# A change to a kernel

A Trainium2 kernel in Tile. Each change is traced through the code before it is run; then its result is given, and at the end why.

## The reference

~~~python
import jax, jax.numpy as jnp
from jax import lax
import numpy as np
D_MODEL = 1024
BATCH = 1
SEQ = 512
DEPTH = 1
CHUNK = 64
Q_BLOCK = 128
N_META = 16
SB_HEADS = 8
SB_HEAD_DIM = 64
GLA_HEADS = 4
GLA_HEAD_DK = 128
GLA_HEAD_DV = 256
GATE_RANK = 16
GATE_TAU = 16.0
D_FF = 2816
CONV_W = 3
N_BRANCHES = 2
EPS = 1e-6
SB_WIDTH = SB_HEADS * SB_HEAD_DIM
GLA_K_WIDTH = GLA_HEADS * GLA_HEAD_DK
GLA_V_WIDTH = GLA_HEADS * GLA_HEAD_DV
IN_WIDTHS = (SB_WIDTH, SB_WIDTH, SB_WIDTH, GLA_K_WIDTH, GLA_K_WIDTH, GLA_V_WIDTH, GLA_V_WIDTH, GATE_RANK, N_BRANCHES * D_MODEL)
IN_TOTAL = 3 * SB_WIDTH + 2 * GLA_K_WIDTH + 2 * GLA_V_WIDTH + GATE_RANK + N_BRANCHES * D_MODEL
kernel_name = "hybrid_stickbreak_gla_convffn_block"
def _rmsnorm(x, g):
    xf = x.astype(jnp.float32)
    y = xf * lax.rsqrt(jnp.mean(xf * xf, axis=-1, keepdims=True) + EPS)
    return (y * g.astype(jnp.float32)).astype(x.dtype)
def _split_cols(a, widths):
    outs, start = [], 0
    for w in widths:
        outs.append(a[..., start:start + w])
        start += w
    return outs
def _heads(a, n_heads):
    b, l, _ = a.shape
    return a.reshape(b, l, n_heads, -1).transpose(0, 2, 1, 3)
def _stick_breaking(q, k, v):
    b, h, lp, dh = q.shape
    nb = lp // Q_BLOCK
    scale = dh ** -0.5
    kpos = jnp.arange(lp)
    qb = q.reshape(b, h, nb, Q_BLOCK, dh).transpose(2, 0, 1, 3, 4)
    def block(args):
        qi, i = args
        z = jnp.einsum('bhqd,bhkd->bhqk', qi, k).astype(jnp.float32) * scale
        qpos = i * Q_BLOCK + jnp.arange(Q_BLOCK)
        strict = kpos[None, :] < qpos[:, None]
        u = jnp.where(strict, jax.nn.log_sigmoid(-z), 0.0)
        tail = lax.cumsum(u, axis=3, reverse=True) - u
        w = jnp.where(strict, jnp.exp(jax.nn.log_sigmoid(z) + tail), 0.0)
        return jnp.einsum('bhqk,bhkd->bhqd', w.astype(v.dtype), v)
    out = lax.map(block, (qb, jnp.arange(nb)))
    return out.transpose(1, 2, 0, 3, 4).reshape(b, h, lp, dh)
def _gla(q, k, v, g):
    b, h, lp, dk = q.shape
    dv = v.shape[-1]
    nc = lp // CHUNK
    def to_chunks(a):
        return a.reshape(b, h, nc, CHUNK, a.shape[-1]).transpose(2, 0, 1, 3, 4)
    qc, kc, vc, gc = to_chunks(q), to_chunks(k), to_chunks(v), to_chunks(g)
    causal = jnp.tril(jnp.ones((CHUNK, CHUNK), dtype=bool))
    def step(state, inp):
        qi, ki, vi, gi = inp
        cum = jnp.cumsum(gi, axis=2)
        diff = cum[:, :, :, None, :] - cum[:, :, None, :, :]
        decay = jnp.exp(jnp.where(causal[None, None, :, :, None], diff, -jnp.inf))
        att = jnp.einsum('bhtd,bhsd,bhtsd->bhts', qi, ki, decay)
        o = jnp.einsum('bhts,bhsv->bhtv', att, vi) + jnp.einsum('bhtd,bhdv->bhtv', qi * jnp.exp(cum), state)
        last = cum[:, :, -1:, :]
        state = jnp.exp(last[:, :, 0, :])[..., None] * state + jnp.einsum('bhsd,bhsv->bhdv', ki * jnp.exp(last - cum), vi)
        return state, o
    state0 = jnp.zeros((b, h, dk, dv), jnp.float32)
    _, oc = lax.scan(step, state0, (qc, kc, vc, gc))
    return oc.transpose(1, 2, 0, 3, 4).reshape(b, h, lp, dv)
def _causal_dwconv(a, w, bias):
    a_p = jnp.pad(a, ((0, 0), (CONV_W - 1, 0), (0, 0)))
    y = lax.conv_general_dilated(a_p, w[:, None, :].astype(a.dtype), window_strides=(1,), padding='VALID',
                                 dimension_numbers=('NWC', 'WIO', 'NWC'), feature_group_count=a.shape[-1])
    return y + bias.astype(a.dtype)
def setup_inputs(seed: int = 0) -> dict:
    key = jax.random.key(seed)
    ks = jax.random.split(key, 20)
    f32 = jnp.float32
    def nrm(k, shape, scale):
        return jax.random.normal(k, shape, f32) * scale
    def gain(k, n):
        return 1.0 + 0.02 * jax.random.normal(k, (DEPTH, n), f32)
    return {
        "x": nrm(ks[0], (BATCH, SEQ, D_MODEL), 1.0),
        "meta_tokens": nrm(ks[1], (N_META, D_MODEL), 1.0),
        "norm_mix_pre": gain(ks[2], D_MODEL),
        "w_in": nrm(ks[3], (DEPTH, D_MODEL, IN_TOTAL), D_MODEL ** -0.5),
        "w_gk_up": nrm(ks[4], (DEPTH, GATE_RANK, GLA_K_WIDTH), GATE_RANK ** -0.5),
        "b_gk": nrm(ks[5], (DEPTH, GLA_K_WIDTH), 0.1),
        "gla_head_norm": gain(ks[6], GLA_HEAD_DV),
        "w_sb_out": nrm(ks[7], (DEPTH, SB_WIDTH, D_MODEL), SB_WIDTH ** -0.5),
        "w_gla_out": nrm(ks[8], (DEPTH, GLA_V_WIDTH, D_MODEL), GLA_V_WIDTH ** -0.5),
        "w_o": nrm(ks[9], (DEPTH, D_MODEL, D_MODEL), D_MODEL ** -0.5),
        "norm_mix_post": gain(ks[10], D_MODEL),
        "norm_ffn_pre": gain(ks[11], D_MODEL),
        "w_ffn_up": nrm(ks[12], (DEPTH, D_MODEL, D_FF), D_MODEL ** -0.5),
        "w_ffn_gate": nrm(ks[13], (DEPTH, D_MODEL, D_FF), D_MODEL ** -0.5),
        "conv_w": nrm(ks[14], (DEPTH, CONV_W, D_FF), CONV_W ** -0.5),
        "conv_b": nrm(ks[15], (DEPTH, D_FF), 0.02),
        "w_ffn_down": nrm(ks[16], (DEPTH, D_FF, D_MODEL), D_FF ** -0.5),
        "norm_ffn_post": gain(ks[17], D_MODEL),
    }
def reference(x, meta_tokens, norm_mix_pre, w_in, w_gk_up, b_gk, gla_head_norm, w_sb_out, w_gla_out, w_o,
              norm_mix_post, norm_ffn_pre, w_ffn_up, w_ffn_gate, conv_w, conv_b, w_ffn_down, norm_ffn_post):
    b, s, _ = x.shape
    L = s + N_META
    Lp = -(-L // Q_BLOCK) * Q_BLOCK
    meta = jnp.broadcast_to(meta_tokens[None].astype(x.dtype), (b, N_META, D_MODEL))
    h = jnp.concatenate([meta, x], axis=1)
    for l in range(DEPTH):
        hn = _rmsnorm(h, norm_mix_pre[l])
        hn_p = jnp.pad(hn, ((0, 0), (0, Lp - L), (0, 0)))
        proj = hn_p @ w_in[l]
        sb_q, sb_k, sb_v, g_q, g_k, g_v, g_r, g_lr, merge = _split_cols(proj, IN_WIDTHS)
        sb = _stick_breaking(_heads(sb_q, SB_HEADS), _heads(sb_k, SB_HEADS), _heads(sb_v, SB_HEADS))
        sb = sb.transpose(0, 2, 1, 3).reshape(b, Lp, SB_WIDTH)[:, :L]
        glog = jax.nn.log_sigmoid((g_lr @ w_gk_up[l] + b_gk[l]).astype(jnp.float32)) / GATE_TAU
        gq = _heads(g_q, GLA_HEADS).astype(jnp.float32) * (GLA_HEAD_DK ** -0.5)
        gk = _heads(g_k, GLA_HEADS).astype(jnp.float32)
        gv = _heads(g_v, GLA_HEADS).astype(jnp.float32)
        o = _gla(gq, gk, gv, _heads(glog, GLA_HEADS))
        o = _rmsnorm(o, gla_head_norm[l])
        o = o.transpose(0, 2, 1, 3).reshape(b, Lp, GLA_V_WIDTH)[:, :L].astype(h.dtype)
        o = o * jax.nn.silu(g_r[:, :L])
        gates = jax.nn.sigmoid(merge[:, :L])
        gate_sb, gate_gla = gates[..., :D_MODEL], gates[..., D_MODEL:]
        mix = (gate_sb * (sb @ w_sb_out[l]) + gate_gla * (o @ w_gla_out[l])) @ w_o[l]
        h = h + _rmsnorm(mix, norm_mix_post[l])
        hn = _rmsnorm(h, norm_ffn_pre[l])
        up = hn @ w_ffn_up[l]
        act = jax.nn.gelu(_causal_dwconv(up, conv_w[l], conv_b[l]), approximate=True)
        ffn = (act * (hn @ w_ffn_gate[l])) @ w_ffn_down[l]
        h = h + _rmsnorm(ffn, norm_ffn_post[l])
    return h[:, N_META:]
_drawn_inputs = setup_inputs
def setup_inputs(seed=0):
    import zlib
    import numpy as np
    out = dict(_drawn_inputs(seed))
    spreads = {}
    factors = {'gla_head_norm': 4.892,
     'norm_mix_post': 3.547,
     'norm_ffn_pre': 3.407,
     'conv_b': 4.79,
     'norm_ffn_post': 4.973}
    for name, (base, spread) in spreads.items():
        noise = np.random.default_rng([zlib.crc32(name.encode()), seed]).standard_normal(out[name].shape)
        drawn = base * np.exp(spread * noise) if base else spread * noise
        out[name] = __import__('jax').numpy.asarray(drawn.astype(out[name].dtype))
    for name, factor in factors.items():
        out[name] = (out[name] * factor).astype(out[name].dtype)
    return out
~~~

## The kernel

This version passes the check below. Parts that the changes do not touch are left out, as marked.

~~~python
import math
from contextlib import ExitStack
import concourse.bass as bass
import concourse.tile as tile
from concourse import mybir
from concourse.masks import make_identity
from concourse._compat import with_exitstack
F32 = mybir.dt.float32
F32R = mybir.dt.float32r
I32 = mybir.dt.int32
AF = mybir.ActivationFunctionType
ALU = mybir.AluOpType
PSUM = bass.MemoryType.PSUM
P = 128
D = 1024
KT = D // P
NM = 16
SEQ = 512
T = NM + SEQ
# ... lines 20 to 25 stand in the diff
FF = 2816
FT = FF // P
EPS = 1e-6
SET_LN_EXP = 6
C_SBQ, C_SBK, C_SBV = 0, 512, 1024
C_GQ, C_GK, C_GV, C_GR, C_LR = 1536, 2048, 2560, 3584, 4608
C_MSB, C_MGLA = 4624, 5648
CHUNKS = [(0, 128), (128, 128), (256, 128), (384, 128), (512, 16)]
LEVELS = (64, 32, 16, 8, 4, 2, 1)
@with_exitstack
def block_kernel(ctx: ExitStack, tc: tile.TileContext, x, meta_tokens, norm_mix_pre, w_in, w_gk_up, b_gk,
                 gla_head_norm, w_sb_out, w_gla_out, w_o, norm_mix_post, norm_ffn_pre, w_ffn_up,
                 w_ffn_gate, conv_w, conv_b, w_ffn_down, norm_ffn_post, out):
    nc = tc.nc
    pe, act, dve, pool, sp = nc.tensor, nc.scalar, nc.vector, nc.gpsimd, nc.sync
    x = x[0]
    out = out[0]
    w_in, w_gk_up, w_sb_out, w_gla_out, w_o = w_in[0], w_gk_up[0], w_sb_out[0], w_gla_out[0], w_o[0]
    w_up, w_gate, w_down = w_ffn_up[0], w_ffn_gate[0], w_ffn_down[0]
    conv_w = conv_w[0]
    psm = ctx.enter_context(tc.tile_pool(name="psm", bufs=2, space=PSUM))
    pss = ctx.enter_context(tc.tile_pool(name="pss", bufs=4, space=PSUM))
    cst = ctx.enter_context(tc.tile_pool(name="cst", bufs=1))
    wp = ctx.enter_context(tc.tile_pool(name="wp", bufs=3))
    def mmt(name):
        return psm.tile([P, 1024], F32, tag="mm", name=name)
    def pst(name):
# ... lines 53 to 59 stand in the diff
        if hi_out is None:
# ... lines 61 to 94 stand in the diff
        dve.tensor_tensor(out=lo, in0=src, in1=f32(hi), op=ALU.subtract)
    def split_v(hi, lo, src):
        dve.tensor_copy(hi, src)
        dve.tensor_tensor(out=lo, in0=src, in1=f32(hi), op=ALU.subtract)
    def tables(n):
        return act.add_instruction(mybir.InstLoadActFuncSet(
            act_func_set_id=n, name=nc.get_next_instruction_name(), engine=mybir.EngineType.Activation, ins=[], outs=[]))
    def sigmoid(pl, x, m, nm, bufs=1):
        e = pl.tile(list(x.shape), F32, tag="lse", name=f"lse{nm}", bufs=bufs)
        act.activation(e, x, AF.Abs)
        if m is not None:
            dve.tensor_scalar(out=m, in0=x, scalar1=0.0, scalar2=None, op0=ALU.min)
        act.activation(e, e, AF.Exp, scale=-1.0)
        act.activation(e, e, AF.Ln, bias=1.0)
        if m is not None:
            dve.tensor_tensor(out=e, in0=m, in1=e, op=ALU.subtract)
        else:
# ... lines 112 to 117 stand in the diff
    tri = cst.tile([P, P], F32R, name="tri")
    neg1 = cst.tile([P, P], F32R, name="neg1")
    ucum = cst.tile([P, P], F32, name="ucum")
    tmpc = cst.tile([P, P], F32, name="tmpc")
    pool.memset(tmpc, -1.0)
    pool.tensor_copy(neg1, tmpc)
    pool.affine_select(out=tmpc, in_=tmpc, compare_op=ALU.is_ge, fill=0.0, base=0, pattern=[[-1, P]], channel_multiplier=1)
    pool.tensor_copy(tri, tmpc)
    pool.memset(ucum, 1.0 / 16.0)
    pool.affine_select(out=ucum, in_=ucum, compare_op=ALU.is_ge, fill=0.0, base=0, pattern=[[1, P]], channel_multiplier=-1)
    g3bc = cst.tile([P, D], F32, name="g3bc")
    ghbc = cst.tile([P, GV], F32, name="ghbc")
    cw = cst.tile([P, 4, FT], F32, name="cw")
    p1 = ExitStack()
    ph = p1.enter_context(tc.tile_pool(name="ph", bufs=1))
    hnh = ph.tile([P, KT, T], F32R, name="hnh")
# ... lines 134 to 148 stand in the diff
            junk = p0.tile([P, D], F32, tag="junk", name=f"junk{i}", bufs=1)
# ... lines 150 to 157 stand in the diff
                for k in range(4):
                    c = (4 * b + k) * P
                    pe.transpose(tv[:, k, :], xs[:rows, c : c + P], ident[:rows, :rows])
                split(hnh[:, 4 * b : 4 * b + 4, t_lo : t_lo + rows], hnl[:, 4 * b : 4 * b + 4, t_lo : t_lo + rows], tv)
    p2 = ExitStack()
    po_ = p2.enter_context(tc.tile_pool(name="po_", bufs=1, side="right"))
    oh = po_.tile([P, 8, TQ], F32R, name="oh")
    ol = po_.tile([P, 8, TQ], F32R, name="ol")
    act.dma_start(ghbc, gla_head_norm[0].partition_broadcast(P))
# ... lines 167 to 193 stand in the diff
            pool.memset(f32(wst), 0.0)
            rlr = plr.tile([P, KT, RANK], F32, name="rlr", bufs=1)
            act.dma_start(rlr, cols(w_in, C_LR, RANK))
            act.copy(wst[:, :, 0:RANK], rlr)
            dve.tensor_tensor(out=wst[:, :, 32 : 32 + RANK], in0=rlr, in1=f32(wst[:, :, 0:RANK]), op=ALU.subtract)
            wg = plr.tile([P, 512], F32R, name="wg", bufs=1)
# ... lines 200 to 208 stand in the diff
            segs = [(pt[:48, 512 - SPLIT : 512], 0, SPLIT), (pt[:48, 512 : 512 + T - SPLIT], SPLIT, T)]
            for k in range(KT):
                for b, xx in enumerate((hnh, hnl)):
                    for dst, lo, hi in segs:
                        pe.matmul(dst, wst[:, k, :], xx[:, k, lo:hi], start=k == 0 and b == 0, stop=k == KT - 1 and b == 1)
            lr = pt[:, 512 - SPLIT : 512 + T - SPLIT]
            gst = plr.tile([P, T], F32R, name="gst", bufs=1)
            pool.memset(f32(gst), 0.0)
            act.copy(gst[0:RANK], lr[0:RANK])
            act.copy(gst[64 : 64 + RANK], lr[0:RANK])
            act.copy(gst[96 : 96 + RANK], lr[32 : 32 + RANK])
            dve.tensor_tensor(out=gst[32 : 32 + RANK], in0=lr[0:RANK], in1=f32(gst[0:RANK]), op=ALU.subtract)
            for c, (t, n) in enumerate(CHUNKS):
                pc = pst(f"pg{c}")
                pe.matmul(pc[:n], gst[:, t : t + n], wg, start=True, stop=True)
                X = plr.tile([P, 512], F32, tag="X", name=f"X{c}")
                dve.tensor_tensor(out=X[:n], in0=pc[:n], in1=bbc[:n], op=ALU.add)
                e = plr.tile([P, 512], F32, tag="e", name=f"e{c}")
                act.activation(e[:n], X[:n], AF.Abs)
                act.activation(e[:n], e[:n], AF.Exp, scale=-1.0)
                act.activation(e[:n], e[:n], AF.Ln, bias=1.0)
                dve.scalar_tensor_tensor(out=G[:n, c, :], in0=X[:n], scalar=0.0, in1=e[:n], op0=ALU.min, op1=ALU.subtract)
# ... lines 231 to 243 stand in the diff
        sr = pg.tile([P, 8, TQ], F32, name="sr")
        def gla(h, k, q, vT):
            pt = mmt(f"cum{h}")
            for c, (t, n) in enumerate(CHUNKS):
                pe.matmul(pt[:, t : t + n], G[:n, c, h * P : (h + 1) * P], ucum[:n, :n], start=True, stop=True)
            cum = pg.tile([P, T], F32, tag="cum", name=f"cum{h}", bufs=1)
            act.copy(cum, pt[:, :T])
            attT = pg.tile([P, T], F32, tag="attT", name=f"attT{h}", bufs=1)
            pool.memset(attT, 0.0)
            for lv in LEVELS:
                n = 512 if lv >= 16 else T
                nb = n // (2 * lv)
                cv = cum[:, :n].rearrange("p (b l) -> p b l", l=2 * lv)
                Dt = pg.tile([P, T], F32, tag="D", name=f"D{h}_{lv}", bufs=2)
                dv = Dt[:, :n].rearrange("p (b l) -> p b l", l=2 * lv)
                dve.tensor_tensor(out=dv, in0=cv, in1=cv[:, :, lv - 1 : lv].broadcast_to([P, nb, 2 * lv]), op=ALU.subtract)
                act.activation(dv[:, :, lv:], dv[:, :, lv:], AF.Exp)
                act.activation(dv[:, :, :lv], dv[:, :, :lv], AF.Exp, scale=-1.0)
                kt = pg.tile([P, T], F32, tag="kt", name=f"kt{h}_{lv}", bufs=2)
                pool.memset(kt, 0.0)
                qt = pg.tile([P, 264], F32, tag="qt", name=f"qt{h}_{lv}", bufs=2)
# ... lines 265 to 268 left out
                dve.tensor_tensor(out=ktv[:, :, :lv], in0=kv[:, :, :lv], in1=dv[:, :, :lv], op=ALU.mult)
                dve.tensor_tensor(out=qtv, in0=qv[:, :, lv:], in1=dv[:, :, lv:], op=ALU.mult)
                pl = pst(f"pl{h}_{lv}")
                for c in range(4):
                    pe.matmul(pl[:, c * 64 : c * 64 + 64], kt[:, c * P : (c + 1) * P], qt[:, c * 64 : c * 64 + 64], start=True, stop=True)
                if n == T:
                    pe.matmul(pl[:, 256:264], kt[:, 400:528], qt[:, 256:264], start=True, stop=True)
# ... lines 276 to 296 left out
            eq = pg.tile([P, T], F32, tag="D", name=f"eq{h}", bufs=2)
# ... lines 298 to 305 left out
            kd = pg.tile([P, T], F32, tag="D", name=f"kd{h}", bufs=2)
# ... lines 307 to 317 left out
            ss = pg.tile([P, 5], F32, tag="ss", name=f"gss{h}", bufs=2)
            dve.memset(ss, 1.0)
            junk = pg.tile([P, GV], F32, tag="gj", name=f"gj{h}", bufs=1)
            S = None
            for c, (t, n) in enumerate(CHUNKS):
                po = pst(f"po{h}_{c}")
                ops = [(ah[:, t : t + n], vh[:, c, :]), (ah[:, t : t + n], vl[:, c, :]), (al[:, t : t + n], vh[:, c, :])]
                if c:
                    a, b = qh[:, t - P : t - P + n], ql[:, t - P : t - P + n]
                    ops += [(a, Sh), (a, Sl), (b, Sh)]
                for i, (a, b) in enumerate(ops):
                    pe.matmul(po[:n, :GV], a, b, start=i == 0, stop=i == len(ops) - 1)
                act.activation(junk[:n], po[:n, :GV], AF.Square, accum_out=ss[:n, c : c + 1])
                dve.tensor_copy(ob[:n, c, :], po[:n, :GV])
                if c < 4:
                    pu = pst(f"pu{h}_{c}")
                    a, b = kh[:, c * P : (c + 1) * P], kl[:, c * P : (c + 1) * P]
                    for i, (aa, bb) in enumerate(((a, vh), (a, vl), (b, vh))):
                        pe.matmul(pu[:, :GV], aa, bb[:, c, :], start=i == 0, stop=i == 2)
                    Sn = pg.tile([P, GV], F32, tag="S", name=f"S{h}_{c}", bufs=2)
                    if c == 0:
                        dve.tensor_copy(Sn, pu[:, :GV])
                    else:
                        dve.scalar_tensor_tensor(out=Sn, in0=S, scalar=el[:, c : c + 1], in1=pu[:, :GV], op0=ALU.mult, op1=ALU.add)
                    S = Sn
                    Sh = pg.tile([P, GV], F32R, tag="Sh", name=f"Sh{h}_{c}", bufs=2)
                    Sl = pg.tile([P, GV], F32R, tag="Sl", name=f"Sl{h}_{c}", bufs=2)
# ... lines 345 to 351 stand in the diff
            for c0, ncs in ((0, 2), (2, 2), (4, 1)):
                tp = pst(f"ot{h}_{c0}")
                for c in range(ncs):
                    t, n = CHUNKS[c0 + c]
                    o = ob[:n, c0 + c, :]
                    dve.scalar_tensor_tensor(out=o, in0=o, scalar=r[:n, c0 + c : c0 + c + 1], in1=ghbc[:n], op0=ALU.mult, op1=ALU.mult)
                    for u in range(2):
                        pe.transpose(tp[:, (2 * u + c) * P : (2 * u + c) * P + n], o[:, u * P : (u + 1) * P], ident[:n, :n])
                t, e = CHUNKS[c0][0], CHUNKS[c0 + ncs - 1][0] + CHUNKS[c0 + ncs - 1][1]
                lo = max(t, T0)
                d = (slice(None), slice(2 * h, 2 * h + 2), slice(lo - T0, e - T0))
                g = pg.tile([P, 2, 256], F32, tag="gated", name=f"gated{h}_{c0}", bufs=1)[:, :, : e - lo]
                dve.tensor_tensor(out=g, in0=tp.rearrange("p (u t) -> p u t", u=2)[:, :, lo - t : e - t], in1=sr[d], op=ALU.mult)
                split(oh[d], ol[d], g)
# ... lines 366 to 368 left out
            if h + 1 < GH:
                kqv = gla_proj(h + 1)
    pm = p1.enter_context(tc.tile_pool(name="pm", bufs=1))
    sbh = pm.tile([P, 4, T], F32R, name="sbh")
    sbl = pm.tile([P, 4, T], F32R, name="sbl")
    tg = pm.tile([P, 8, TQ], F32, name="tg")
# ... lines 375 to 387 stand in the diff
                o, n = slice(64 * hd, 64 * hd + 64), slice(64 - 64 * hd, 128 - 64 * hd)
                pool.memset(f32(hi[n, hd, :]), 0.0)
                pool.memset(f32(lo[n, hd, :]), 0.0)
# ... lines 391 to 397 stand in the diff
            vl = pa.tile([P, 5, P], F32R, tag="vl", name=f"svl{j}", bufs=2)
            tp = pst(f"svt{j}")
            for c in range(4):
                pe.transpose(tp[:, c * P : (c + 1) * P], vT[:, c * P : (c + 1) * P], ident)
            split(vh[:, 0:4, :], vl[:, 0:4, :], tp.rearrange("p (c v) -> p c v", c=4))
            tp = pst(f"svu{j}")
            pe.transpose(tp[:16, :P], vT[:, 512:528], ident)
            split(vh[:16, 4, :], vl[:16, 4, :], tp[:16, :P])
            return (*r, vh, vl)
        def logits(dst, k, q, hd, ks, qs, st):
            for i, (a, b) in enumerate(((k[0], q[0]), (k[0], q[1]), (k[1], q[0]))):
                pe.matmul(dst, a[:, ks], b[:, hd, qs], start=st and i == 0, stop=False, skip_group_check=True)
        def softplus(z, n, rows, nm, i):
            e = pa.tile([P, 512], F32, tag="e", name=f"e{nm}", bufs=2)
            act.activation(e[:rows, :n], z, AF.Abs)
            act.activation(e[:rows, :n], e[:rows, :n], AF.Exp, scale=-1.0)
            act.activation(e[:rows, :n], e[:rows, :n], AF.Ln, bias=1.0)
            v = pa.tile([P, 512], F32, tag="v", name=f"v{nm}", bufs=2)
            dve.scalar_tensor_tensor(out=v[:rows, :n], in0=z, scalar=0.0, in1=e[:rows, :n], op0=ALU.max, op1=ALU.add)
            return v
        def strict(ap, base, pattern):
            pool.affine_select(out=ap, in_=ap, compare_op=ALU.is_ge, fill=0.0, base=base, pattern=pattern, channel_multiplier=-1)
        def parts(src, tag, nm, rows, n, shape, bufs=1):
            hi = pa.tile(shape, F32R, tag=tag + "h", name=f"{tag}h{nm}", bufs=bufs)
            lo = pa.tile(shape, F32R, tag=tag + "l", name=f"{tag}l{nm}", bufs=bufs)
            split_v(hi[:rows, :n], lo[:rows, :n], src)
            return hi, lo
        def two(dst, lhs, hl, c1):
            for i in range(2):
                pe.matmul(dst, lhs, hl[i][c1], start=False, stop=False, skip_group_check=True)
        def weights(z, rows, n, nm, masks, tag, bufs):
# ... lines 429 to 432 left out
        def sb(j, kh, kl, qh, ql, vh, vl):
# ... lines 434 to 452 left out
            v3 = softplus(z3, 288, P, f"3{j}", 3)
# ... lines 454 to 471 left out
            for hd in range(2):
                R = S(64 * hd, 64 * hd + 64)
                act.copy(sbh[R, j, 0:16], pm16[:64, 16 * hd : 16 * hd + 16])
                dve.tensor_tensor(out=sbl[R, j, 0:16], in0=pm16[:64, 16 * hd : 16 * hd + 16], in1=f32(sbh[R, j, 0:16]), op=ALU.subtract)
            for hd in range(2):
# ... lines 477 to 479 left out
                for i in (2, 1, 0):
                    t = max(i * P, NM)
                    n = T - t
                    nm = f"{i}{j}_{hd}"
                    z = pst(f"z{nm}")[:, :n]
                    logits(z, k, q, hd, S(i * P, i * P + P), S(t, T), True)
                    vi = softplus(z, n, P, nm, i)
                    dg = i * P + P - t
                    strict(vi[:, :dg], t - i * P - 1, [[1, dg]])
                    vp = parts(vi[:, :n], f"v{i}", nm, P, n, [P, n])
                    two(z, tri, vp, (S(0, P), S(0, n)))
                    for ip, pp in done:
                        two(z[:, ip * P - t :], neg1, pp, (S(0, P), S(0, T - ip * P)))
                    two(z[:, 384 - t :], neg1, c3p, (S(0, P), S(144 * hd, 144 * hd + 144)))
                    done.append((i, vp))
                    wts.append((i, t, weights(z, P, n, nm, lambda w: strict(w[:, :dg], t - i * P - 1, [[1, dg]]), f"w{i}", 1)))
                po = pst(f"po{j}_{hd}")
                first = True
                for i, t, wt in reversed(wts):
                    for a, b in ((vh, wt[0]), (vl, wt[0]), (vh, wt[1])):
                        pe.matmul(po[:64, t - NM :], a[:, i, R], b, start=first, stop=False, skip_group_check=True)
                        first = False
                for a, b in ((vh, w3[0]), (vl, w3[0]), (vh, w3[1])):
                    pe.matmul(po[:64, 384 - NM :], a[:, 3, R], b[:, 144 * hd : 144 * hd + 144], start=False, stop=False, skip_group_check=True)
                for a, b in ((vh, ws[0]), (vl, ws[0]), (vh, ws[1])):
                    pe.matmul(po[:64, 512 - NM :], a[:16, 4, R], b[:16, 32 * hd + 16 : 32 * hd + 32], start=False, stop=True, skip_group_check=True)
# ... lines 506 to 514 stand in the diff
            sb(j, *r)
            if j < 3:
                r = sb_proj(j + 1)
            gated_gla(2 * j)
            gated_gla(2 * j + 1)
    p2.close()
    p2 = ExitStack()
    pr = p2.enter_context(tc.tile_pool(name="pr", bufs=1, side="right"))
    mh = pr.tile([P, 8, TQ], F32R, name="mh")
# ... lines 524 to 538 stand in the diff
    hb = pf.tile([P, 4, D], F32, name="hb")
    p3 = ExitStack()
    pn = p3.enter_context(tc.tile_pool(name="pn", bufs=1))
    h2h = pn.tile([P, KT, TQ], F32R, name="h2h")
    h2l = pn.tile([P, KT, TQ], F32R, name="h2l")
    act.dma_start(g3bc, norm_ffn_post[0].partition_broadcast(P))
    with tc.tile_pool(name="pw", bufs=1) as pw:
        g1bc = pw.tile([P, D], F32, name="g1bc")
        g2bc = pw.tile([P, D], F32, name="g2bc")
        act.dma_start(g1bc, norm_mix_post[0].partition_broadcast(P))
        act.dma_start(g2bc, norm_ffn_pre[0].partition_broadcast(P))
        cr = pw.tile([FT, 4, P], F32, name="cr")
        act.dma_start(cr[:, 0:3, :], conv_w.rearrange("r (m p) -> m r p", p=P))
        act.dma_start(cr[:, 3, :], conv_b[0].rearrange("(m p) -> m p", p=P))
        tp = pst("cwt")
# ... lines 554 to 571 stand in the diff
            dve.scalar_tensor_tensor(out=hh[:n], in0=pt[:n], scalar=r, in1=g1bc[:n], op0=ALU.mult, op1=ALU.mult)
            dve.tensor_tensor(out=hh[:n], in0=hh[:n], in1=xt[:n], op=ALU.add)
            hs = pw.tile([P, D], F32, tag="hs", name=f"hs{i}", bufs=2)
            ss2 = pw.tile([P, 1], F32, tag="ss2", name=f"wst{i}", bufs=2)
            act.activation(hs[:n], hh[:n], AF.Square, accum_out=ss2[:n])
            r = rstd_of(pw, ss2[:n], D, f"ffn{i}")
            dve.scalar_tensor_tensor(out=hs[:n], in0=hh[:n], scalar=r, in1=g2bc[:n], op0=ALU.mult, op1=ALU.mult)
            for b in range(2):
                tp = pst(f"ht{i}_{b}")
                tv = tp.rearrange("p (k t) -> p k t", k=4)[:, :, :n]
                for k in range(4):
                    c = (4 * b + k) * P
                    pe.transpose(tv[:, k, :], hs[:n, c : c + P], ident[:n, :n])
                split(h2h[:, 4 * b : 4 * b + 4, t : t + n], h2l[:, 4 * b : 4 * b + 4, t : t + n], tv)
    p2.close()
    pq = ctx.enter_context(tc.tile_pool(name="pq", bufs=1, side="right"))
    fh = pq.tile([P, FT, SEQ], F32R, name="fh")
# ... lines 589 to 606 stand in the diff
    with tc.issue_after(last_gelu.ins):
        tables(SET_LN_EXP)
    p3.close()
    with tc.tile_pool(name="pd", bufs=1) as pd:
        QC = 256
        wdh = pd.tile([P, FT, QC], F32R, name="wdh")
        wdl = pd.tile([P, FT, QC], F32R, name="wdl")
# ... lines 614 to 616 left out
        def down(c0, ncol, dsts):
            step = 1024 // ncol
            for k0 in range(0, FT, step):
                nk = min(step, FT - k0)
                wh, wl = load_w(w_down[k0 * P : (k0 + nk) * P, c0 : c0 + ncol].rearrange("(k p) m -> p k m", p=P), nk, f"d{c0}_{k0}")
                for kk in range(nk):
                    k = k0 + kk
                    for i in range(4):
                        t = slice(i * P, i * P + P)
                        for q, (a, b) in enumerate(((fh, wh), (fh, wl), (fl, wh))):
                            pe.matmul(dsts[i], a[:, k, t], b[:, kk, :], start=k == 0 and q == 0, stop=k == FT - 1 and q == 2)
        junk = pd.tile([P, 512], F32, name="dj")
        yb = pd.tile([P, 4, D], F32, name="yb")
        def stats(i, src, c0, q):
            n = src.shape[-1]
            act.activation(junk[:, :n], src, AF.Square, accum_out=ssq[:, i, q : q + 1])
            dve.tensor_tensor(out=yb[:, i, c0 : c0 + n], in0=src, in1=g3bc[:, c0 : c0 + n], op=ALU.mult)
# ... lines 634 to 640 left out
        for k0 in range(0, FT, 4):
            nk = min(4, FT - k0)
            load_w(w_down[k0 * P : (k0 + nk) * P, 768:].rearrange("(k p) m -> p k m", p=P), nk, f"e{k0}",
                   hi_out=wdh[:, k0 : k0 + nk, :], lo_out=wdl[:, k0 : k0 + nk, :])
        pl = [mmt("e01"), mmt("e23")]
        for i in range(4):
            dst = pl[i // 2][:, (i % 2) * 512 : (i % 2) * 512 + QC]
# ... lines 648 to 662 left out
def kernel(**inputs):
# ... lines 664 to 669 left out
    for name in _INS:
        a = _np.ascontiguousarray(inputs[name])
        arrays[f"in_{name}_dram"] = a
        args.append(nc.dram_tensor(f"in_{name}_dram", a.shape, mybir.dt.from_np(a.dtype), kind="ExternalInput").ap())
    for i, (shape, dtype) in enumerate(_OUTS):
        args.append(nc.dram_tensor(f"out_{i}_dram", shape, mybir.dt.from_np(_np.dtype(dtype)), kind="ExternalOutput").ap())
# ... lines 676 to 679 left out
~~~

## The check

Each version is built for the chip and then run in the instruction-level simulator with its race detector on. The run must end, and the outputs must be finite and agree with the reference within bounds. A version can fail by a data race, a semaphore race, a deadlock, NaN or inf, wrong values, a read of memory that it has not written, or a refusal by the build. The simulator fills memory that was never written with NaN and refuses most reads of bytes that still belong to an earlier tile. Tile gives a tile its slot at its first write; tiles of one tag take their slots in the order in which the code first writes them, while other ready work may be reordered; a deadlock over slots is found when the kernel is built. The race detector takes semaphore waits and drains, with what follows from them, as order. Queue order serves between TensorE's matmuls and transposes, except in the row-tile case below; on another engine it does not order a compute instruction's write after an earlier compute instruction's read, whatever the distance. It also counts as data races, when nothing orders them, two engines on one PSUM bank and 32-partition quadrant, reads included; two matmuls from different row tiles of one tiling mode into one bank and quadrant; and two Pool instructions in which different Q7 cores both read or both write the same 16 partitions, the cores being counted from each operand's start partition. A wait on an engine's compute instruction covers its earlier compute instructions. Most reads of SBUF or PSUM bytes last written under another tensor's name are refused, padding included.

## Change 1, to the kernel above

~~~diff
--- before.py
+++ after.py
@@ -20,6 +20,10 @@
 SPLIT = 272
 T0 = 14
 TQ = T - T0
+ALL = ((0, SPLIT), (SPLIT, T))
+LATE = ((T0, SPLIT), (SPLIT, T))
+OUTS = ((0, SPLIT - T0), (SPLIT - T0, TQ))
+FFNS = ((0, 256), (256, TQ))
 SBH, SBD = 8, 64
 GH, GK, GV = 4, 128, 256
 RANK = 16
@@ -53,7 +57,7 @@
         return pss.tile([P, 512], F32, tag="s", name=name)
     def f32(ap):
         return ap.bitcast(F32)
-    def load_w(src, nk, name, view=None, hi_out=None, lo_out=None):
+    def load_w(src, nk, name, hi_out=None, lo_out=None, lo_eng=pool):
         ncol = src.shape[-1]
         raw = wp.tile([P, nk, ncol], F32, tag="raw", name=f"raw_{name}")
         sp.dma_start(raw, src)
@@ -61,34 +65,33 @@
             hi_out = wp.tile([P, nk, ncol], F32R, tag="wh", name=f"wh_{name}", bufs=2)
             lo_out = wp.tile([P, nk, ncol], F32R, tag="wl", name=f"wl_{name}", bufs=2)
         act.copy(hi_out, raw)
-        pool.tensor_tensor(out=lo_out, in0=raw, in1=f32(hi_out), op=ALU.subtract)
+        lo_eng.tensor_tensor(out=lo_out, in0=raw, in1=f32(hi_out), op=ALU.subtract)
         return hi_out, lo_out
     def cols(w, c0, n=P):
         return w[:, c0 : c0 + n].rearrange("(k p) m -> p k m", p=P)
-    def proj(w, xh, xl, t0, name, off=0, apart=False):
+    def proj(w, xh, xl, segs, name, apart=False):
         wh, wl = w
-        nk = wh.shape[1]
-        m = wh.shape[2]
+        nk, m = wh.shape[1], wh.shape[2]
+        (l0, l1), (_, l2) = segs
         pt = mmt(f"pt_{name}")
-        segs = [(pt[:m, 512 - SPLIT + t0 : 512], t0, SPLIT), (pt[:m, 512 : 512 + T - SPLIT], SPLIT, T)]
+        segs = [(pt[:m, 512 - l1 + l0 : 512], l0, l1), (pt[:m, 512 : 512 + l2 - l1], l1, l2)]
         steps = [(k, a, b) for k in range(nk) for a, b in ((wh, xh), (wh, xl), (wl, xh))]
         for grp in ([[s] for s in segs] if apart else [segs]):
             for n, (k, a, b) in enumerate(steps):
                 for dst, lo, hi in grp:
-                    pe.matmul(dst, a[:, k, :], b[:, k, lo - off : hi - off], start=n == 0, stop=n == len(steps) - 1)
-        return pt[:m, 512 - SPLIT + t0 : 512 + T - SPLIT]
+                    pe.matmul(dst, a[:, k, :], b[:, k, lo:hi], start=n == 0, stop=n == len(steps) - 1)
+        return pt[:m, 512 - l1 + l0 : 512 + l2 - l1]
     def rstd_of(pl, ss, n, name):
         shp = list(ss.shape)
+        r0 = pl.tile(shp, F32, tag="rs_r", name=f"r0_{name}")
+        act.activation(r0, ss, AF.Ln, scale=1.0 / n, bias=epst[: shp[0]])
+        act.activation(r0, r0, AF.Exp, scale=-0.5)
         v = pl.tile(shp, F32, tag="rs_v", name=f"v_{name}")
-        dve.tensor_scalar(out=v, in0=ss, scalar1=1.0 / n, scalar2=EPS, op0=ALU.mult, op1=ALU.add)
-        r0 = pl.tile(shp, F32, tag="rs_r", name=f"r0_{name}")
-        act.activation(r0, v, AF.Ln)
-        act.activation(r0, r0, AF.Exp, scale=-0.5)
+        dve.tensor_scalar(out=v, in0=ss, scalar1=-0.5 / n, scalar2=-0.5 * EPS, op0=ALU.mult, op1=ALU.add)
         a = pl.tile(shp, F32, tag="rs_a", name=f"a_{name}")
         dve.tensor_tensor(out=a, in0=r0, in1=r0, op=ALU.mult)
         dve.tensor_tensor(out=a, in0=a, in1=v, op=ALU.mult)
-        dve.tensor_scalar(out=a, in0=a, scalar1=-0.5, scalar2=1.5, op0=ALU.mult, op1=ALU.add)
-        dve.tensor_tensor(out=a, in0=a, in1=r0, op=ALU.mult)
+        dve.scalar_tensor_tensor(out=a, in0=a, scalar=1.5, in1=r0, op0=ALU.add, op1=ALU.mult)
         return a
     def split(hi, lo, src):
         act.copy(hi, src)
@@ -112,6 +115,8 @@
             dve.scalar_tensor_tensor(out=e, in0=x, scalar=0.0, in1=e, op0=ALU.min, op1=ALU.subtract)
         act.activation(e, e, AF.Exp)
         return e
+    epst = cst.tile([P, 1], F32, name="epst")
+    dve.memset(epst, EPS)
     tables(SET_LN_EXP)
     ident = cst.tile([P, P], F32, name="ident")
     make_identity(nc, ident)
@@ -134,15 +139,15 @@
     hnl = ph.tile([P, KT, T], F32R, name="hnl")
     with tc.tile_pool(name="p0", bufs=2, side="right") as p0:
         g0bc = p0.tile([P, D], F32, name="g0bc", bufs=1)
-        xts = []
-        for i in range(5):
+        order = (1, 2, 0, 3, 4)
+        xts = {}
+        for i in order:
             rows = P if i else NM
-            xt = p0.tile([P, D], F32, name=f"xt{i}", bufs=1)
-            sp.dma_start(xt[:rows], x[(i - 1) * P : i * P, :] if i else meta_tokens)
-            if i == 0:
-                act.dma_start(g0bc, norm_mix_pre[0].partition_broadcast(P))
-            xts.append(xt)
-        for i in range(5):
+            xts[i] = p0.tile([P, D], F32, name=f"xt{i}", bufs=1)
+            sp.dma_start(xts[i][:rows], x[(i - 1) * P : i * P, :] if i else meta_tokens)
+            if i == 1:
+                sp.dma_start(g0bc, norm_mix_pre[0].partition_broadcast(P))
+        for i in order:
             rows = P if i else NM
             t_lo = NM + (i - 1) * P if i else 0
             xt = xts[i]
@@ -150,8 +155,12 @@
             ss = p0.tile([P, 1], F32, tag="ss", name=f"ss{i}")
             act.activation(junk[:rows], xt[:rows], AF.Square, accum_out=ss[:rows])
             r = rstd_of(p0, ss[:rows], D, f"in{i}")
-            xs = p0.tile([P, D], F32, tag="xs", name=f"xs{i}")
-            dve.scalar_tensor_tensor(out=xs[:rows], in0=xt[:rows], scalar=r, in1=g0bc[:rows], op0=ALU.mult, op1=ALU.mult)
+            xs = p0.tile([P, D], F32, tag="xs", name=f"xs{i}", bufs=3)
+            if i == 0:
+                act.mul(xs[:rows], xt[:rows], r)
+                last_xs = pool.tensor_tensor(out=xs[:rows], in0=xs[:rows], in1=g0bc[:rows], op=ALU.mult)
+            else:
+                xs_dve = dve.scalar_tensor_tensor(out=xs[:rows], in0=xt[:rows], scalar=r, in1=g0bc[:rows], op0=ALU.mult, op1=ALU.mult)
             for b in range(2):
                 tp = pst(f"tp{i}_{b}")
                 tv = tp.rearrange("p (k t) -> p k t", k=4)[:, :, :rows]
@@ -167,27 +176,28 @@
     with ExitStack() as pgs:
         pgc = pgs.enter_context(tc.tile_pool(name="pgc", bufs=1))
         mk = {}
-        for h in LEVELS:
-            m = pgc.tile([P, 264], F32, name=f"mk{h}")
-            pool.memset(m, 1.0)
-            v4 = m[:, :256].rearrange("p (c b i) -> p c b i", c=4, i=h)
-            pool.affine_select(out=v4, in_=v4, compare_op=ALU.is_ge, fill=0.0, base=0,
-                               pattern=[[0, 4], [-2 * h, 64 // h], [0, h]], channel_multiplier=1)
-            pool.affine_select(out=v4, in_=v4, compare_op=ALU.is_ge, fill=0.0, base=h - 1,
-                               pattern=[[0, 4], [2 * h, 64 // h], [0, h]], channel_multiplier=-1)
-            if h <= 8:
-                vt = m[:, 256:264].rearrange("p (b i) -> p b i", i=h)
-                pool.affine_select(out=vt, in_=vt, compare_op=ALU.is_ge, fill=0.0, base=-112,
-                                   pattern=[[-2 * h, 8 // h], [0, h]], channel_multiplier=1)
-                pool.affine_select(out=vt, in_=vt, compare_op=ALU.is_ge, fill=0.0, base=112 + h - 1,
-                                   pattern=[[2 * h, 8 // h], [0, h]], channel_multiplier=-1)
-            mk[h] = m
         mkd = pgc.tile([P, T], F32, name="mkd")
-        pool.memset(mkd, 1.0)
-        vd = mkd[:, :512].rearrange("p (c t) -> p c t", c=4)
-        pool.affine_select(out=vd, in_=vd, compare_op=ALU.is_equal, fill=0.0, base=0, pattern=[[0, 4], [-1, P]], channel_multiplier=1)
-        pool.affine_select(out=mkd[:, 512:], in_=mkd[:, 512:], compare_op=ALU.is_equal, fill=0.0, base=-112,
-                           pattern=[[-1, 16]], channel_multiplier=1)
+        with tc.issue_after(last_xs.ins):
+            for h in LEVELS:
+                m = pgc.tile([P, 264], F32, name=f"mk{h}")
+                pool.memset(m, 1.0)
+                v3 = m[:, :64].rearrange("p (b i) -> p b i", i=h)
+                pool.affine_select(out=v3, in_=v3, compare_op=ALU.is_ge, fill=0.0, base=0,
+                                   pattern=[[-2 * h, 64 // h], [0, h]], channel_multiplier=1)
+                pool.affine_select(out=v3, in_=v3, compare_op=ALU.is_ge, fill=0.0, base=h - 1,
+                                   pattern=[[2 * h, 64 // h], [0, h]], channel_multiplier=-1)
+                if h <= 8:
+                    vt = m[:, 256:264].rearrange("p (b i) -> p b i", i=h)
+                    pool.affine_select(out=vt, in_=vt, compare_op=ALU.is_ge, fill=0.0, base=-112,
+                                       pattern=[[-2 * h, 8 // h], [0, h]], channel_multiplier=1)
+                    pool.affine_select(out=vt, in_=vt, compare_op=ALU.is_ge, fill=0.0, base=112 + h - 1,
+                                       pattern=[[2 * h, 8 // h], [0, h]], channel_multiplier=-1)
+                dve.tensor_copy(m[:, 64:256].rearrange("p (c t) -> p c t", c=3), m[:, :64].unsqueeze(1).broadcast_to([P, 3, 64]))
+                mk[h] = m
+            pool.memset(mkd, 1.0)
+            pool.affine_select(out=mkd[:, 512:], in_=mkd[:, 512:], compare_op=ALU.is_equal, fill=0.0, base=-112,
+                               pattern=[[-1, 16]], channel_multiplier=1)
+        dve.tensor_copy(mkd[:, :512].rearrange("p (c t) -> p c t", c=4), ident.unsqueeze(1).broadcast_to([P, 4, P]))
         G = pgc.tile([P, 5, 512], F32, name="G")
         with tc.tile_pool(name="plr", bufs=2) as plr:
             wst = plr.tile([P, KT, 48], F32R, name="wst", bufs=1)
@@ -200,9 +210,10 @@
             pool.memset(f32(wg), 0.0)
             rwg = plr.tile([RANK, 512], F32, name="rwg", bufs=1)
             act.dma_start(rwg, w_gk_up)
-            for q in (0, 32, 96):
-                dve.tensor_copy(wg[q : q + RANK, :], rwg)
-            dve.tensor_tensor(out=wg[64 : 64 + RANK, :], in0=rwg, in1=f32(wg[0:RANK, :]), op=ALU.subtract)
+            with tc.issue_after(xs_dve.ins):
+                for q in (0, 32, 96):
+                    dve.tensor_copy(wg[q : q + RANK, :], rwg)
+                dve.tensor_tensor(out=wg[64 : 64 + RANK, :], in0=rwg, in1=f32(wg[0:RANK, :]), op=ALU.subtract)
             bbc = plr.tile([P, 512], F32, name="bbc", bufs=1)
             act.dma_start(bbc, b_gk[0].partition_broadcast(P))
             pt = mmt("pt_lr")
@@ -231,13 +242,13 @@
         def gla_proj(h):
             r = []
             for nm, c0, sc in (("k", C_GK + h * P, 1.0), ("q", C_GQ + h * P, GK ** -0.5)):
-                pt = proj(load_w(cols(w_in, c0), KT, f"g{nm}{h}"), hnh, hnl, 0, f"g{nm}{h}", apart=h == 0)
+                pt = proj(load_w(cols(w_in, c0), KT, f"g{nm}{h}"), hnh, hnl, ALL, f"g{nm}{h}", apart=h == 0)
                 t = pgc.tile([P, T], F32, tag=f"g{nm}", name=f"g{nm}{h}", bufs=2)
                 act.mul(t, pt, sc)
                 r.append(t)
             vT = pgc.tile([P, 2, T], F32, tag="gv", name=f"gv{h}", bufs=2)
             for u in range(2):
-                pt = proj(load_w(cols(w_in, C_GV + (2 * h + u) * P), KT, f"gv{h}_{u}"), hnh, hnl, 0, f"gv{h}_{u}")
+                pt = proj(load_w(cols(w_in, C_GV + (2 * h + u) * P), KT, f"gv{h}_{u}"), hnh, hnl, ALL, f"gv{h}_{u}")
                 act.copy(vT[:, u, :], pt)
             return (*r, vT)
         pg = pgs.enter_context(tc.tile_pool(name="pg", bufs=1))
@@ -345,7 +356,7 @@
                     split_v(Sh, Sl, S)
             r = rstd_of(pg, ss, GV, f"o{h}")
             for u in (2 * h, 2 * h + 1):
-                pt = proj(load_w(cols(w_in, C_GR + u * P), KT, f"gr{u}"), hnh, hnl, T0, f"gr{u}")
+                pt = proj(load_w(cols(w_in, C_GR + u * P), KT, f"gr{u}"), hnh, hnl, LATE, f"gr{u}")
                 act.copy(sr[:, u, :], pt)
                 e = sigmoid(pg, sr[:, u, :], None, f"r{u}")
                 dve.tensor_tensor(out=sr[:, u, :], in0=sr[:, u, :], in1=e, op=ALU.mult)
@@ -375,13 +386,13 @@
     with tc.tile_pool(name="pa", bufs=1) as pa:
         def sb_proj(j):
             r = []
-            pt = proj(load_w(cols(w_in, C_SBK + j * P), KT, f"sk{j}"), hnh, hnl, 0, f"sk{j}")
+            pt = proj(load_w(cols(w_in, C_SBK + j * P), KT, f"sk{j}"), hnh, hnl, ALL, f"sk{j}")
             hi = pa.tile([P, T], F32R, tag="kh", name=f"kh{j}", bufs=2)
             lo = pa.tile([P, T], F32R, tag="kl", name=f"kl{j}", bufs=2)
             split(hi, lo, pt)
             r += [hi, lo]
             sc = SBD ** -0.5
-            pt = proj(load_w(cols(w_in, C_SBQ + j * P), KT, f"sq{j}"), hnh, hnl, 0, f"sq{j}")
+            pt = proj(load_w(cols(w_in, C_SBQ + j * P), KT, f"sq{j}"), hnh, hnl, ALL, f"sq{j}")
             hi = pa.tile([P, 2, T], F32R, tag="qh", name=f"qh{j}", bufs=1)
             lo = pa.tile([P, 2, T], F32R, tag="ql", name=f"ql{j}", bufs=1)
             for hd in range(2):
@@ -391,7 +402,7 @@
                 act.mul(hi[o, hd, :], pt[o], sc)
                 dve.scalar_tensor_tensor(out=lo[o, hd, :], in0=pt[o], scalar=sc, in1=f32(hi[o, hd, :]), op0=ALU.mult, op1=ALU.subtract)
             r += [hi, lo]
-            pt = proj(load_w(cols(w_in, C_SBV + j * P), KT, f"sv{j}"), hnh, hnl, 0, f"sv{j}")
+            pt = proj(load_w(cols(w_in, C_SBV + j * P), KT, f"sv{j}"), hnh, hnl, ALL, f"sv{j}")
             vT = pa.tile([P, T], F32, tag="vT", name=f"vT{j}", bufs=1)
             act.copy(vT, pt)
             vh = pa.tile([P, 5, P], F32R, tag="vh", name=f"svh{j}", bufs=2)
@@ -506,9 +517,9 @@
                 act.copy(sbh[R, j, NM:], po[:64, :])
                 dve.tensor_tensor(out=sbl[R, j, NM:], in0=po[:64, :], in1=f32(sbh[R, j, NM:]), op=ALU.subtract)
         def gated_gla(j):
-            pt = proj(load_w(cols(w_in, C_MGLA + j * P), KT, f"mg{j}"), hnh, hnl, T0, f"mg{j}")
+            pt = proj(load_w(cols(w_in, C_MGLA + j * P), KT, f"mg{j}"), hnh, hnl, LATE, f"mg{j}")
             e = sigmoid(pa, pt, tg[:, j, :], f"g{j}")
-            pt = proj(load_w(cols(w_gla_out, j * P), 8, f"go{j}"), oh, ol, T0, f"go{j}", off=T0)
+            pt = proj(load_w(cols(w_gla_out, j * P), 8, f"go{j}"), oh, ol, OUTS, f"go{j}")
             dve.tensor_tensor(out=tg[:, j, :], in0=pt, in1=e, op=ALU.mult)
         r = sb_proj(0)
         for j in range(4):
@@ -524,15 +535,19 @@
     ml = pr.tile([P, 8, TQ], F32R, name="ml")
     woh = pr.tile([P, 8, D], F32R, name="woh")
     wol = pr.tile([P, 8, D], F32R, name="wol")
+    mst = pr.tile([P, 8, 34], F32R, name="mst")
+    pool.memset(f32(mst), 0.0)
     with tc.tile_pool(name="pc", bufs=2) as pc:
         for j in range(8):
-            pt = proj(load_w(cols(w_in, C_MSB + j * P), KT, f"ms{j}"), hnh, hnl, T0, f"ms{j}")
+            pt = proj(load_w(cols(w_in, C_MSB + j * P), KT, f"ms{j}"), hnh, hnl, LATE, f"ms{j}")
             m = pc.tile([P, TQ], F32, tag="m", name=f"m{j}")
             e = sigmoid(pc, pt, m, f"s{j}", 2)
-            pt = proj(load_w(cols(w_sb_out, j * P), 4, f"so{j}"), sbh, sbl, T0, f"so{j}")
+            pt = proj(load_w(cols(w_sb_out, j * P), 4, f"so{j}"), sbh, sbl, LATE, f"so{j}")
             dve.tensor_tensor(out=e, in0=pt, in1=e, op=ALU.mult)
             dve.tensor_tensor(out=e, in0=e, in1=tg[:, j, :], op=ALU.add)
             split_v(mh[:, j, :], ml[:, j, :], e)
+            dve.tensor_copy(mst[:, j, 0:2], f32(mh[:, j, 0:2]))
+            dve.tensor_copy(mst[:, j, 32:34], f32(ml[:, j, 0:2]))
             load_w(cols(w_o, j * P), 8, f"o{j}", hi_out=woh[:, :, j * P : (j + 1) * P], lo_out=wol[:, :, j * P : (j + 1) * P])
     p1.close()
     pf = ctx.enter_context(tc.tile_pool(name="pf", bufs=1))
@@ -554,18 +569,31 @@
         for r in range(4):
             pe.transpose(tp[:, r * FT : (r + 1) * FT], cr[:, r, :], ident[:FT, :FT])
         act.copy(cw, tp[:, : 4 * FT].rearrange("p (r m) -> p r m", r=4))
-        for i in range(5):
-            n = P if i else NM - T0
-            t = (i - 1) * P + NM - T0 if i else 0
-            xt = pw.tile([P, D], F32, tag="xr", name=f"xr{i}", bufs=2)
-            act.dma_start(xt[:n], x[(i - 1) * P : i * P, :] if i else meta_tokens[T0:, :])
+        def mixed(i):
             pt = mmt(f"wo{i}")
+            n = P if i else 34
             for hf in range(2):
                 c = slice(hf * 512, hf * 512 + 512)
-                for k in range(8):
-                    for q, (a, b) in enumerate(((mh, woh), (mh, wol), (ml, woh))):
-                        pe.matmul(pt[:n, c], a[:, k, t : t + n], b[:, k, c], start=k == 0 and q == 0, stop=k == 7 and q == 2)
+                if i:
+                    t = (i - 1) * P + NM - T0
+                    ops = [(a[:, k, t : t + P], b[:, k, c]) for k in range(8) for a, b in ((mh, woh), (mh, wol), (ml, woh))]
+                else:
+                    ops = [(mst[:, k, :], b[:, k, c]) for k in range(8) for b in (woh, wol)]
+                for q, (a, b) in enumerate(ops):
+                    pe.matmul(pt[:n, c], a, b, start=q == 0, stop=q == len(ops) - 1)
+            return pt
+        for i in (1, 2, 3, 4, 0):
+            n = P if i else NM - T0
+            t = (i - 1) * P if i else SEQ
+            xt = pw.tile([P, D], F32, tag="xr", name=f"xr{i}", bufs=2)
+            act.dma_start(xt[:n], x[t : t + P, :] if i else meta_tokens[T0:, :])
+            pt = mixed(i)
             hh = hb[:, i - 1, :] if i else pw.tile([P, D], F32, tag="hs", name="h0", bufs=2)
+            if not i:
+                low = pw.tile([P, D], F32, tag="hs", name="low", bufs=2)
+                act.copy(low[:n], pt[32 : 32 + n])
+                dve.tensor_tensor(out=low[:n], in0=pt[:n], in1=low[:n], op=ALU.add)
+                pt = low
             ss = pw.tile([P, 1], F32, tag="ss", name=f"wss{i}", bufs=2)
             act.activation(hh[:n], pt[:n], AF.Square, accum_out=ss[:n])
             r = rstd_of(pw, ss[:n], D, f"mix{i}")
@@ -589,18 +617,20 @@
     fl = pq.tile([P, FT, SEQ], F32R, name="fl")
     with tc.tile_pool(name="pu", bufs=2) as pu:
         for m in range(FT):
-            pt = proj(load_w(cols(w_up, m * P), KT, f"up{m}"), h2h, h2l, T0, f"up{m}", off=T0, apart=m < 2)
+            pt = proj(load_w(cols(w_up, m * P), KT, f"up{m}"), h2h, h2l, FFNS, f"up{m}", apart=m < 2)
             y = pu.tile([P, SEQ], F32, tag="y", name=f"cy{m}")
-            act.activation(y, pt[:, 2:TQ], AF.Identity, scale=cw[:, 2, m : m + 1], bias=cw[:, 3, m : m + 1])
-            dve.scalar_tensor_tensor(out=y, in0=pt[:, 1 : TQ - 1], scalar=cw[:, 1, m : m + 1], in1=y, op0=ALU.mult, op1=ALU.add)
-            dve.scalar_tensor_tensor(out=y, in0=pt[:, 0:SEQ], scalar=cw[:, 0, m : m + 1], in1=y, op0=ALU.mult, op1=ALU.add)
+            act.activation(y, pt[:, 0:SEQ], AF.Identity, scale=cw[:, 2, m : m + 1], bias=cw[:, 3, m : m + 1])
+            for r, d in ((1, 1), (0, 2)):
+                c = cw[:, r, m : m + 1]
+                dve.scalar_tensor_tensor(out=y[:, d:], in0=pt[:, : SEQ - d], scalar=c, in1=y[:, d:], op0=ALU.mult, op1=ALU.add)
+                dve.scalar_tensor_tensor(out=y[:, :d], in0=pt[:, TQ - d :], scalar=c, in1=y[:, :d], op0=ALU.mult, op1=ALU.add)
             last_gelu = act.activation(y, y, AF.Gelu_apprx_tanh)
             wh, wl = load_w(cols(w_gate, m * P), KT, f"ga{m}")
             pg_ = pst(f"ga{m}")
             for lo, hi in ((0, 256), (256, 512)) if m < 2 else ((0, 512),):
                 for k in range(KT):
                     for q, (a, b) in enumerate(((wh, h2h), (wh, h2l), (wl, h2h))):
-                        pe.matmul(pg_[:, lo:hi], a[:, k, :], b[:, k, NM - T0 + lo : NM - T0 + hi], start=lo == 0 and k == 0 and q == 0,
+                        pe.matmul(pg_[:, lo:hi], a[:, k, :], b[:, k, lo:hi], start=lo == 0 and k == 0 and q == 0,
                                   stop=k == KT - 1 and q == 2, skip_group_check=True)
             dve.tensor_tensor(out=y, in0=pg_, in1=y, op=ALU.mult)
             split(fh[:, m, :], fl[:, m, :], y)
~~~

### Trace

1. Hunks in order.
- Segment tables `ALL`, `LATE`, `OUTS`, `FFNS`.
- `load_w` drops `view` and gains `lo_eng`.
- `proj` takes segments and loses `off`.
- `rstd_of` takes eps through a bias tile `epst`, with a refactored Newton step.
- The input loop runs in order 1,2,0,3,4, with `xs` bufs 3 and chunk 0 scaled on ScalarE and Pool.
- The masks are built on 64 columns and copied by VectorE; `mkd` comes from `ident`; `issue_after` is put around the Pool mask work and the `wg` copies.
- `proj` calls are converted.
- New tile `mst` [128,8,34].
- The out-projection loop runs 1..4 then 0, with `mixed` and `low`; h2 columns are reordered so that the two meta tokens come last.
- The conv and gate indices are adapted.

2. `proj` segments. ALL: l0=0, l1=272, l2=528, so the destinations are pt[240:512] and pt[512:768], and the return 240:768 has 528 columns. LATE: 254:512 and 512:768, returning 514 columns. OUTS reads `oh` at 0:258 and 258:514; the destinations are 254:512 and 512:768, 514 columns. Each old `lo - off` with off=14 gives the same columns. FFNS: destinations 256:512 and 512:770, where the second is 258 columns inside bank 1; the return 256:770 is 514 columns. Each segment stays in one bank with its own start flag.

3. `rstd_of`. v = -0.5(ss/n + eps); r0 = exp(-0.5 ln(ss/n + eps)); a = r0²·v; the result is (a+1.5)·r0, the same Newton step as before. Is `epst` written before its first read? `dve.memset(epst, EPS)` precedes every call, and the closure name is bound by then. `epst[: shp[0]]` is [rows,1], a per-partition bias, which ScalarE takes as a pointer operand. For `ss` of [P,5] one bias per partition still serves.

4. Input loop. All five `xts[i]` have their own names and bufs=1, as the live list had before. Chunk 0 does `act.mul(xs[:rows], xt[:rows], r)`, a [16,1] scale, and then Pool multiplies in place by `g0bc`. All operands are SBUF and start at partition 0, so each Q7 core keeps its own partitions. The transpose reads xs[:16], all of it written. `t_lo` is computed from i, so the order does not move columns. `last_xs` is bound at i=0 and `xs_dve` last at i=4.

5. Could `issue_after` close a cycle? Edges go only to instructions on the named instruction's engine. `last_xs` needs `xs`, `g0bc` and r, none of which comes from the mask instructions. `xs_dve` at i=4 needs nothing from `wg`. The VectorE mask copies wait on Pool, which waits on chunk 0's scaling; no link leads back.

6. Masks. The old pattern had step 0 over c, so each 64-column group was identical. v3 covers 64//h blocks of h, 64 columns; the copy fills 64:256 with three repeats, and source and destination do not overlap. The tail 256:264 is unchanged. The old `mkd` selected p == t in each of four chunks, which is `ident` four times. The memset of `mkd` precedes the copy, and Tile tracks that write after write. Columns 512: stay with Pool. `unsqueeze` does not appear in the unchanged printed lines; used before `broadcast_to` it yields a step-0 source dimension, which a read may have.

7. `mst`. The memset zeroes all of it; columns 0:2 receive mh and 32:34 receive ml for each j, after `split_v` writes them. For i=0, M=34 and 16 steps per bank: rows 0:2 = mh·(woh+wol), rows 32:34 = ml·(woh+wol). Their sum contains the old three products plus the small ml·wol. Both bank halves have their own start. `act.copy(low[:n], pt[32:34])` starts in quadrant 1, written since M=34. Then VectorE adds pt[:2], one PSUM input, both inputs starting in quadrant 0. `low` orders ScalarE before VectorE.

8. Slots of tag `hs`, bufs=2, at i=0. The tile() call for h0 comes first, but slots follow first writes: `low`, then `h0` (Square), then `hs`. hs3 and hs4 are released after their transposes. `hs` needs a third slot: `low` has its last read at `hh = pt*r*g1bc`, before `hh += xt` and before the Square into `hs`. So `low`'s slot is free, and there is no cycle. The tags `rs_r`, `rs_v`, `rs_a` at bufs 1: the first r is read by that same `hh` line before the second call rewrites it.

9. Space at the out-projection, in bytes per partition.
- cst: five tiles of 512, 4096, 1024, 352, and epst padded to 32 = 8064.
- wp: 7×4096 = 28672.
- pf: 16384.
- pn: 2×16448 = 32896.
- pr: 2×16448 + 2×32768 + 1088 = 99520.
- pw: 4096+4096+2048+8192+8192+64+64+96 = 26848.

The sum is 212384. The Trainium skill's SBUF page gives 224 KiB less 16 KiB of scratch, about 208 KiB. It fits by about 450.

10. Space in the merge phase: 8064 + 28672 + ph 33792 + pm 33344 + pr 99520 + pc (four of 2080) 8320 = 211712, which fits by about 1,100. The attention phases grow only by the 32 of `epst`. In p0 `xs` grows by 4096, while cst, wp, ph and p0 together stay near 112 KB.

11. h2 order and conv. For i≥1, t=(i-1)·128 writes h2 columns 0..511, while `mixed` reads mh at (i-1)·128+2; i=0 writes 512:514 with meta 14 and 15. x rows t:t+128 match. Conv: r=1,d=1 gives y[1:] += up[0:511] and y[0] += column 513, meta 15. r=0,d=2 gives y[2:] += up[0:510], y[0] += column 512 (meta 14), y[1] += column 513. All are correct causal taps. Scalar operands are as legal as in step 3, VectorE taking one PSUM input each.

12. Gate branch. b[:, k, lo:hi] over 0..512 now names tokens 0..511, agreeing with y. For m<2 the start flag stands only at lo==0. The PSUM page says that start clears the bank's bits, so the second half overwrites first and then adds; it is sound.

13. Did removing `off` or `view` strand a caller? Every printed call is converted. The left-out lines cannot be checked here; the printed `load_w` body never used `view`.

14. Weighing. No fault was found in the indices, slots, orders or operands. The riskiest new access is `low` in the two-slot `hs` tag, closed by the `hh` scalar_tensor_tensor that last reads it before `hs` is written. The remaining doubt is the space margin of about 450 bytes and the unprinted lines. The forecast is that the version will pass.

Verdict before the run: it passes the check (chance of passing: 84 in 100).

### Result

The version passed the check.

## Why change 1 passed

A near version gave wrong values:

~~~text
output 0 (1, 512, 1024): relative error 3.759e-01 (under 2e-2 is asked for); farthest at (0, 151, 916): -2.1754331588745117 for -14.075666427612305
~~~

From that version to this one (the hunks that bear on the fault; 3 others are left out):

~~~diff
--- before.py
+++ after.py
@@ -541,5 +543,5 @@
             m = pc.tile([P, TQ], F32, tag="m", name=f"m{j}")
             e = sigmoid(pc, pt, m, f"s{j}", 2)
-            pt = proj(load_w(cols(w_sb_out, j * P), 4, f"so{j}"), sbh, sbl, OUTS, f"so{j}")
+            pt = proj(load_w(cols(w_sb_out, j * P), 4, f"so{j}"), sbh, sbl, LATE, f"so{j}")
             dve.tensor_tensor(out=e, in0=pt, in1=e, op=ALU.mult)
             dve.tensor_tensor(out=e, in0=e, in1=tg[:, j, :], op=ALU.add)
~~~

The place where the version could most easily break is which token columns each `proj` call reads. `off` is gone, so a segment table now indexes the operand directly. `oh` and `ol` are `TQ` = 514 wide and already start at token 14, so `OUTS` (0 to 514) fits. `sbh` and `sbl` are declared `[P, 4, T]`, 528 wide from token 0, so they need `LATE` (14 to 528). The line that keeps it right is `proj(load_w(cols(w_sb_out, j * P), 4, f"so{j}"), sbh, sbl, LATE, f"so{j}")`.

The near version passed `OUTS` there. That gives the same 514 columns in the same PSUM positions, so no shape check objects. Columns 0:16 and `NM:` of both tiles are written, so nothing unwritten is read. Each token's gate then multiplies the attention output of the token 14 places earlier: finite wrong values, relative error 3.759e-01. The message names no line; the printed differing line changes which data is multiplied. The three other hunks are not printed; the heading above the diff sets them apart as not bearing on the fault. The deciding rule comes from the code. In the kernel before the change the call passed `T0` with `off` at its default 0, which protected it.

On a chip. No chip run of this version is shown, and a pass in the simulator leaves that open.

The trace in hindsight. The deciding point is operand width against segment table. Step 2 recounts rightly (240:768, 254:768, 256:770) and ties `OUTS` to `oh`, but never pairs `LATE` with the 528-wide `sbh`. Step 13 says only that "Every printed call is converted". So the real risk was passed over, and step 14 named `low` in the `hs` slots instead. The sums recount: 212384 leaves about 450, and 211712 leaves about 1,100. The pass settles those margins in the build, the `unsqueeze` copies, the `issue_after` edges and the slot order of `low`, `h0` and `hs`. Step 13 left the unprinted lines open.

To carry over. When an offset argument is replaced by segment tables, check at each call which token column 0 of that operand holds; two tables of equal segment widths fit the same destination and, where the operand holds the columns of both, differ only in values.
